# A change to a kernel

A Trainium2 kernel in Tile for eight cores. Each change is traced through the code before it is run; then its result is given, and at the end why.

## The inputs

From the reference program:

~~~python
D_MODEL = 2048
BATCH = 1
SEQ = 256
DEPTH = 2
GRID_W = 64
CTX_LEN = 256
MIX_WIDTH = D_MODEL
A_HEAD_DIM = 128
A_WIDTH = D_MODEL // 2
A_HEADS = A_WIDTH // A_HEAD_DIM
B_HEADS = 4
B_VAL_WIDTH = D_MODEL // 2
B_VAL_DIM = B_VAL_WIDTH // B_HEADS
B_KEY_WIDTH = B_VAL_WIDTH // 2
B_KEY_DIM = B_KEY_WIDTH // B_HEADS
GATE_RANK = 16
GLA_GATE_TEMP = 16.0
C_HEAD_DIM = 128
C_HEADS = D_MODEL // (2 * C_HEAD_DIM)
C_VAL_DIM = 2 * C_HEAD_DIM
Q_BLOCK = 128
CHUNK = 32
ROPE_BASE = 10000.0
EPS = 1e-6
N_EVEN = (DEPTH + 1) // 2
N_ODD = DEPTH // 2
EVEN_IN_WIDTH = 4 * A_WIDTH + 2 * B_KEY_WIDTH + B_VAL_WIDTH + 2 * GATE_RANK + MIX_WIDTH
ODD_IN_WIDTH = 4 * MIX_WIDTH
kernel_name = "hybrid_hgrn2_gla_diffattn_dit"
_drawn_inputs = setup_float32
def setup_float32(seed: int = 0) -> dict:
    key = jax.random.key(0)
    ks = jax.random.split(key, 20)
    f32 = jnp.float32
    D = D_MODEL
    def nrm(k, shape, scale):
        return jax.random.normal(k, shape, f32) * scale
    return {
        "x": nrm(ks[0], (BATCH, SEQ, D), 1.0),
        "c": nrm(ks[1], (BATCH, D), 1.0),
        "ctx": nrm(ks[2], (BATCH, CTX_LEN, D), 1.0),
        "c_ctx": nrm(ks[3], (D,), 1.0),
        "norm_gain": 1.0 + nrm(ks[4], (DEPTH, D), 0.02),
        "w_ada": nrm(ks[5], (DEPTH, D, 3 * D), 0.5 * D ** -0.5),
        "b_ada": nrm(ks[6], (DEPTH, 3 * D), 0.02),
        "lb_logits": nrm(ks[7], (DEPTH + 1, A_WIDTH), 0.1),
        "w_in_even": nrm(ks[8], (N_EVEN, D, EVEN_IN_WIDTH), D ** -0.5),
        "w_a2": nrm(ks[9], (N_EVEN, 2, GATE_RANK, B_KEY_WIDTH), GATE_RANK ** -0.5),
        "b_a2": nrm(ks[10], (N_EVEN, 2, B_KEY_WIDTH), 0.1),
        "a_out_gain": 1.0 + nrm(ks[11], (N_EVEN, A_HEAD_DIM), 0.02),
        "b_out_gain": 1.0 + nrm(ks[12], (N_EVEN, B_VAL_DIM), 0.02),
        "w_out_even": nrm(ks[13], (N_EVEN, MIX_WIDTH, D), MIX_WIDTH ** -0.5),
        "w_in_odd": nrm(ks[14], (N_ODD, D, ODD_IN_WIDTH), D ** -0.5),
        "q_norm_gain": 1.0 + nrm(ks[15], (N_ODD, C_HEAD_DIM), 0.02),
        "k_norm_gain": 1.0 + nrm(ks[16], (N_ODD, C_HEAD_DIM), 0.02),
        "lambda_qk": nrm(ks[17], (N_ODD, 4, C_HEAD_DIM), 0.1),
        "c_out_gain": 1.0 + nrm(ks[18], (N_ODD, C_VAL_DIM), 0.02),
        "w_out_odd": nrm(ks[19], (N_ODD, MIX_WIDTH, D), MIX_WIDTH ** -0.5),
    }
def setup_float32(seed=0):
    import zlib
    import numpy as np
    out = dict(_drawn_inputs(seed))
    spreads = {}
    factors = {'norm_gain': 7.25,
     'lb_logits': 8.0,
     'b_a2': 8.0,
     'a_out_gain': 8.0,
     'b_out_gain': 8.0,
     'q_norm_gain': 8.0,
     'k_norm_gain': 8.0,
     'c_out_gain': 8.0}
    for name, (base, spread) in spreads.items():
        noise = np.random.default_rng([zlib.crc32(name.encode()), seed]).standard_normal(out[name].shape)
        drawn = base * np.exp(spread * noise) if base else spread * noise
        out[name] = __import__('jax').numpy.asarray(drawn.astype(out[name].dtype))
    for name, factor in factors.items():
        out[name] = (out[name] * factor).astype(out[name].dtype)
    return out
def setup_inputs():
    return {k: jnp.asarray(v).astype(jnp.bfloat16) for k, v in setup_float32(0).items()}
~~~

## The kernel

This version passes the check below. Parts that the changes do not touch are left out, as marked.

~~~python
import numpy as np
import concourse.bass as bass
import concourse.tile as tile
from concourse import mybir
BF = mybir.dt.bfloat16
F32 = mybir.dt.float32
U16 = mybir.dt.uint16
F16 = mybir.dt.float16
F32R = mybir.dt.float32r
AF = mybir.ActivationFunctionType
OP = mybir.AluOpType
AX = mybir.AxisListType
MS = bass.MemoryType
KT = 16
SEG = 256
# ... lines 16 to 28 left out
def _tables():
    ident = np.eye(128)
    ones = np.ones((128, 128))
# ... lines 32 to 37 left out
    t = np.arange(SEG)
    cos = np.zeros((128, SEG))
    sin = np.zeros((128, SEG))
# ... lines 41 to 46 left out
    tab = np.concatenate([ident, ones, rot, cos, sin], axis=1).astype(np.float16)
    s = np.arange(128)[:, None]
    u = np.arange(128)[None, :]
    same = (s // 64) == (u // 64)
# ... lines 51 to 57 left out
def kernel(tc, ins, outs):
# ... lines 59 to 68 left out
    with ExitStack() as st:
        def pool(name, bufs=1, space=None):
            kw = dict(name=name, bufs=bufs)
# ... lines 72 to 74 left out
        const = pool("const")
        wp = pool("wp")
        big = pool("big")
        tmp = pool("tmp", 2)
        ps_mm = pool("ps_mm", 3, MS.PSUM)
        ps_s = pool("ps_s", 1, MS.PSUM)
        ps_t = pool("ps_t", 1, MS.PSUM)
# ... lines 82 to 93 left out
        def load(out_, in_, after=None):
# ... lines 95 to 103 left out
            hist.append(i)
        xs = [big.tile([128, 2, 2048], BF, name=f"xs{s}", tag="b8", bufs=4) for s in range(2)]
# ... lines 106 to 112 left out
        ones = tab[:, 128:256]
# ... lines 114 to 119 left out
        wada, wb = {}, {}
        bqk_off = pid * 512 - (pid // 2) * 896 + 4096
        vr = const.tile([46, 128], BF, name="vr")
        def load_ada(l, sec):
            w = wp.tile([128, KT, 256], BF, name=f"wada{l}{sec}", tag="wada", bufs=3)
# ... lines 125 to 129 left out
        def load_blk(slot, i, nm, off, parts=1):
            if i == 0:
                pair[slot] = wp.tile([128, 2, KT, 128], BF, name="we_" + nm, tag="wblk", bufs=5)
            w = pair[slot]
            n = KT // parts
            for q in range(parts):
                load(w[:, i, q * n:q * n + n], win_d[:, q * n:q * n + n, bass.ds(off, 128)])
            wb[nm] = w[:, i]
# ... lines 138 to 162 left out
        wz = const.tile([128, KT, 32], BF, name="wz")
# ... lines 164 to 172 left out
        load_blk(2, 1, "bv", pid * 128 + 5120)
# ... lines 174 to 176 left out
        load_blk(4, 0, "gA", pid * 128 + 6176)
        load_blk(4, 1, "gB", pid * 128 + 7200)
# ... lines 179 to 186 left out
        wo_e = wp.tile([128, KT, 256], BF, name="wo_e")
        load(wo_e[:], ins["w_out_even"].rearrange("l (kt p) c -> l p kt c", p=128)[0])
        def load_odd(nm, sec):
            w = wp.tile([128, KT, 256], BF, name=f"wo_{nm}", tag="wblk", bufs=5)
            load(w[:], wod_d[:, :, bass.ds(pid * 256 + sec * 2048, 256)])
            wb[nm] = w
# ... lines 193 to 206 left out
        def mm(o, l, r, a, b):
            return nc.tensor.matmul(o, lhsT=l, rhs=r, start=a, stop=b)
        def tt(o, a, b, op):
            return nc.vector.tensor_tensor(out=o, in0=a, in1=b, op=op)
# ... lines 211 to 214 left out
        def rsq(o, i, n):
            act(o, i, AF.Ln, bias=epsc[:, 0:1], scale=1.0 / n)
            act(o, o, AF.Exp, scale=-0.5)
        def logsig(x, n):
# ... lines 219 to 222 left out
            ls = tmp.tile([128, n], F32, name="ls_o", tag="ls_o")
            nc.vector.scalar_tensor_tensor(out=ls[:], in0=x, scalar=0.0, in1=a[:], op0=OP.min, op1=OP.subtract)
            return ls
        def sig_a(x, n):
            a = tmp.tile([128, n], F32, name="ls_a", tag="ls_a")
            act(a[:], x, AF.Abs)
            act(a[:], a[:], AF.Exp, scale=-1.0)
            act(a[:], a[:], AF.Ln, bias=1.0)
            return a
        def sig_b(x, n, a):
            ls = tmp.tile([128, n], F32, name="ls_o", tag="ls_o")
            nc.vector.scalar_tensor_tensor(out=ls[:], in0=x, scalar=0.0, in1=a[:], op0=OP.min, op1=OP.subtract)
            act(ls[:], ls[:], AF.Exp)
            return ls
        def sig(x, n):
            ls = logsig(x, n)
            act(ls[:], ls[:], AF.Exp)
            return ls
        turn = [0]
        def allgather(every, mine):
            turn[0] += 1
            with tc.collective(replica_groups=GROUP, shared_outs=[every], sems=1, stream=turn[0] % 3) as cc:
                (recv,) = cc.sems
                inc = cc.remote_dma_broadcast_einops(every, mine, remote_sem=recv, repeat="R p f -> S p R f")
                cc.wait_inc(recv, inc, acquire=[every])
        def mmacc(o, wt, rhs, last=True):
            for kt in range(KT):
                mm(o, wt[:, kt, :], rhs[:, kt, :], kt == 0, last and kt == KT - 1)
        scm = {(h, q): const.tile([128, 2, 2, 128], F32R, name=f"scm{h}{q}") for h in range(2) for q in range(2)}
        kim = [const.tile([128, 2, SEG], F32R, name=f"kim{h}") for h in range(2)]
# ... lines 253 to 256 left out
        zsb = [const.tile([128, SEG], F16, name=f"zsb{q}") for q in range(2)]
# ... lines 258 to 260 left out
        def silu_c():
            pvc = ps_t.tile([128, 32], F32, name="pvc", tag="t")
# ... lines 263 to 270 left out
        def ada_mm(l, sec, psv):
            for j in range(2):
                for kt in range(KT):
                    mm(psv[:, j, :], wada[l, sec][:, kt, j * 128:(j + 1) * 128], scb[:, kt::16], kt == 0, kt == KT - 1)
        def ada_sec(l, sec, out_, before=None):
            ps = ps_mm.tile([128, 2, 2], F32, name="adaps", tag="mm")
# ... lines 277 to 280 left out
            return tt(out_, ps[:], vt[:, b0:b0 + 7:6].unsqueeze(2).broadcast_to([128, 2, 2]), OP.add)
        xnT = [big.tile([128, KT, SEG], F16, name=f"xnT{s}", tag="b8", bufs=4) for s in range(2)]
        xr, xn_ = {}, {}
        def prep_sq(t, split):
# ... lines 285 to 287 left out
            r = tmp.tile([128, 1], F32, name="xr", bufs=4)
            if split == "dve":
                nc.vector.scalar_tensor_tensor(out=junk[:, :], in0=xt, scalar=1.0, in1=xt,
                                               op0=OP.mult, op1=OP.mult, accum_out=ss[:, 0:1])
            elif split:
                act(junk[:, 0:1152], xt[:, 0:1152], AF.Square, accum=ss[:, 0:1])
                nc.vector.scalar_tensor_tensor(out=junk[:, 1152:], in0=xt[:, 1152:], scalar=1.0, in1=xt[:, 1152:],
                                               op0=OP.mult, op1=OP.mult, accum_out=ss[:, 1:2])
                tt(ss[:, 0:1], ss[:, 0:1], ss[:, 1:2], OP.add)
            else:
                act(junk[:, :], xt, AF.Square, accum=ss[:, 0:1])
            rsq(r[:], ss[:, 0:1], 2048.0)
            xr[t] = r
        def prep_xn(t):
            xt = xs[t // 2][:, t % 2]
            xn = tmp.tile([128, 2048], F16, name="xn", tag="E")
            nc.vector.tensor_scalar(out=xn[:], in0=xt, scalar1=xr[t][:], scalar2=None, op0=OP.mult)
# ... lines 305 to 309 left out
        def prep_trm(t, g):
            xn = xn_[t]
            pool_, tag = (ps_u, "u") if t < 3 else ((ps_s, "s"), (ps_t, "t"))[g]
# ... lines 313 to 324 left out
        def warm(n, src=tab, w=512):
            pw = ps_s.tile([128, 512], F32, name="pw", tag="s")
            for _ in range(n):
# ... lines 328 to 335 left out
        pv = ps_t.tile([128, 46], F32, name="pv", tag="t")
# ... lines 337 to 342 left out
        allgather(adae[:], adam[:].rearrange("p a b c -> p (a b c)"))
# ... lines 344 to 349 left out
        for c in range(2):
            nc.vector.scalar_tensor_tensor(out=G0[:, :, c::2], in0=ev[:, :, 1, c::2], scalar=1.0, in1=ng, op0=OP.add, op1=OP.mult)
# ... lines 352 to 358 left out
        def small2():
            pv2 = ps_t.tile([128, 9], F32, name="pv2", tag="t")
            mm(pv2[:], vr2[:], ident[0:9, 0:9], True, True)
            nc.vector.tensor_copy(vt2[:], pv2[:])
            nc.vector.tensor_reduce(out=lbm[:, 0:1], in_=vt2[:, 0:3], axis=AX.X, op=OP.max, negate=True)
            act(lbm[:, 1:4], vt2[:, 0:3], AF.Exp, bias=lbm[:, 0:1])
            nc.vector.tensor_reduce(out=lbm[:, 4:5], in_=lbm[:, 1:4], axis=AX.X, op=OP.add)
            nc.vector.reciprocal(lbm[:, 4:5], lbm[:, 4:5])
            nc.vector.tensor_mul(lb[:, 0:1], lbm[:, 1:2], lbm[:, 4:5])
            nc.vector.tensor_scalar(out=lb[:, 1:2], in0=lb[:, 0:1], scalar1=-1.0, scalar2=1.0, op0=OP.mult, op1=OP.add)
            nc.vector.tensor_scalar(out=lb[:, 2:3], in0=lb[:, 0:1], scalar1=-1.0, scalar2=None, op0=OP.add)
        def adaln_h(xT, cond, on_act=True):
            for kt in range(KT):
                r, ci = kt // 2, (kt % 2) * 2 + cond
                if kt % 4 == 3:
                    nc.gpsimd.tensor_scalar(out=xT[:, kt, :], in0=xT[:, kt, :],
                                            scalar1=G0[:, r, ci:ci + 1], scalar2=SH0[:, r, ci:ci + 1],
                                            op0=OP.mult, op1=OP.add)
                elif kt % 4 == 1 and on_act:
                    act(xT[:, kt, :], xT[:, kt, :], AF.Identity, scale=G0[:, r, ci:ci + 1], bias=SH0[:, r, ci:ci + 1])
                else:
                    nc.vector.tensor_scalar(out=xT[:, kt, :], in0=xT[:, kt, :],
                                            scalar1=G0[:, r, ci:ci + 1], scalar2=SH0[:, r, ci:ci + 1],
                                            op0=OP.mult, op1=OP.add)
            return xT
        sh1m = const.tile([128, 6], F32, name="sh1m")
        Tst = {}
        carry = {}
        def decays(head, lf, scale, s):
            P = dec_P(lf)
            return dec_E(head, scale, *dec_D(head, P, s))
        def dec_P(lf):
            P = tmp.tile([128, 513], F32, name="P", tag="P")
            nc.vector.memset(P[:, 0:1], 0.0)
            nc.vector.tensor_tensor_scan(out=P[:, 1:513], data0=onec[:].broadcast_to([128, 512]), data1=lf, initial=0.0, op0=OP.mult, op1=OP.add)
            return P
        def dec_D(head, P, s):
            D = tmp.tile([128, 2, SEG], F32, name="D", tag="D", bufs=1)
            for d in range(2):
                lo = 1 if d == 0 else 256
                m0 = 32 + 256 * d
                tt(D[:, d].rearrange("p (c j) -> p c j", j=64), P[:, lo:lo + 256].rearrange("p (c j) -> p c j", j=64),
                   P[:, m0:m0 + 193:64].unsqueeze(2).broadcast_to([128, 4, 64]), OP.subtract)
            dl = tmp.tile([128, 2, 4], F32, name="dl")
            M = P[:, 0:512].rearrange("p (d c j) -> p d c j", d=2, j=64)[:, :, :, 32]
            tt(dl[:, :, 0:3], M[:, :, 1:4], M[:, :, 0:3], OP.subtract)
            if s == 0:
                cr = tmp.tile([128, 2], F32, name="cr", tag=f"cr{head}")
                tt(cr[:, 0:1], P[:, 256:257], P[:, 224:225], OP.subtract)
                tt(cr[:, 1:2], P[:, 288:289], P[:, 256:257], OP.subtract)
                carry[head] = cr
                nc.vector.memset(dl[:, :, 3:4], 0.0)
            else:
                cr = carry[head]
                tt(dl[:, 0, 3:4], P[:, 32:33], cr[:, 0:1], OP.add)
                nc.vector.scalar_tensor_tensor(out=dl[:, 1, 3:4], in0=P[:, 512:513], scalar=P[:, 480:481],
                                               in1=cr[:, 1:2], op0=OP.subtract, op1=OP.add)
            return D, dl
        def dec_E(head, scale, D, dl):
            E = tmp.tile([128, 4, SEG], F32, name="E", tag="E")
            act(E[:, 0::3, :], D[:], AF.Exp, scale=scale)
            act(E[:, 1:3, :], D[:], AF.Exp, scale=-scale)
            Ed = tmp.tile([128, 2, 4], F32, name="Ed", tag=f"Ed{head}")
            act(Ed[:], dl[:], AF.Exp, scale=scale)
            return E, Ed
        class Scan:
            def __init__(self, head, s):
                self.head, self.s = head, s
# ... lines 427 to 429 left out
            def ph1q(self, q, scale=None):
                self.qd = qd = tmp.tile([128, 2, SEG], F32R, name="qd", tag="qd")
                if scale is None:
                    tt(qd[:], q.broadcast_to([128, 2, SEG]), self.E[:, 0::2, :], OP.mult)
                else:
                    nc.vector.scalar_tensor_tensor(out=qd[:], in0=q.broadcast_to([128, 2, SEG]), scalar=scale, in1=self.E[:, 0::2, :],
                                                   op0=OP.mult, op1=OP.mult)
            def ph1k(self, k):
                self.ki = ki = tmp.tile([128, 2, SEG], F32R, name="ki", tag="ki")
                tt(ki[:], k, self.E[:, 1::2, :], OP.mult)
                if self.s == 0:
                    self.ph1b()
            def ph1b(self):
                head, ki = self.head, self.ki
                for d in range(2):
                    nc.gpsimd.tensor_copy(kim[head][:, d, :].rearrange("p (c h j) -> p h c j", c=4, h=2)[:, d],
                                   ki[:, d, :].rearrange("p (c h j) -> p h c j", c=4, h=2)[:, d])
            def ph2(self):
                qd, ki, head = self.qd, self.ki, self.head
                pk = ps_t.tile([128, 2, 2, 128], F32, name="pk", tag="t")
# ... lines 450 to 453 left out
                for d in range(2):
                    for t in range(2):
                        sl = slice(t * 128, t * 128 + 128)
                        for h in range(2):
                            kk = kim[head] if h == d else ki
# ... lines 459 to 461 left out
            def kt(self):
                self.kiT = tmp.tile([128, 2, 2, 128], F32R, name="kiT", tag="kiT", bufs=1)
                nc.scalar.copy(self.kiT[:], self.pk[:])
            def cp(self):
                head, pss = self.head, self.pss
                sc = scm[head, self.s]
                nc.vector.copy_predicated(out=sc[:].rearrange("p a b c -> p (a b c)"), mask=mask[:],
                                          data=pss[:].rearrange("p a b c -> p (a b c)"))
            def ph3(self):
                head, v, kiT, Ed = self.head, self.v, self.kiT, self.Ed
                self.pu = pu = [ps_u.tile([128, 2, 2, 128], F32, name="pu", tag="u") for h in range(2)]
                for d in range(2):
                    for t in range(2):
                        for h in range(2):
                            pr = slice(h * 64, h * 64 + 64)
                            mm(pu[h][:, d, t], kiT[pr, d, t, :], v[pr, t, :], True, True)
            def chain(self):
                head, pu, Ed = self.head, self.pu, self.Ed
                self.S = S = {}
                for i in range(4):
                    for d in range(2):
                        c = i if d == 0 else 3 - i
                        U = pu[c % 2][:, d, c // 2, :]
                        prev = Tst.get((head, d))
                        T = tmp.tile([128, 128], F32, name="T", tag=f"T{head}{d}")
                        if prev is None:
                            nc.vector.tensor_copy(T[:], U)
                        else:
                            if i == 0:
                                e = Ed[:, d, 3:4]
                            else:
                                ci = (c - 1) if d == 0 else c
                                e = Ed[:, d, ci:ci + 1]
                            Sb = tmp.tile([128, 128], F32R, name="Sb", tag=f"Sb{d}", bufs=4)
                            if d == 0 or head == 1:
                                nc.scalar.mul(Sb[:], prev[:], e)
                            else:
                                nc.gpsimd.tensor_scalar(out=Sb[:], in0=prev[:], scalar1=e, scalar2=None, op0=OP.mult)
                            S[d, c] = Sb
                            if not (self.s == 1 and i == 3):
                                nc.vector.scalar_tensor_tensor(out=T[:], in0=prev[:], scalar=e, in1=U, op0=OP.mult, op1=OP.add)
                        Tst[head, d] = T
            def ph4(self):
                head, v, qd, S, sc = self.head, self.v, self.qd, self.S, scm[self.head, self.s]
                self.po = po = (ps_o if head == 0 else ps_mm).tile([128, SEG], F32, name="po", tag=("o", "mm")[head])
                for t in range(2):
                    sl = slice(t * 128, t * 128 + 128)
                    todo = [(v[:, t, :], sc[:, d, t, :], sl) for d in range(2)]
                    for c in (2 * t, 2 * t + 1):
                        for d in range(2):
                            if (d, c) in S:
                                cs = slice(c * 64, c * 64 + 64)
                                todo.append((S[d, c][:], qd[:, d, cs], cs))
                    for i, (l, r, o) in enumerate(todo):
                        mm(po[:, o], l, r, i == 0, i == len(todo) - 1)
# ... lines 517 to 542 stand in the diff
        sc_ = {(h, s): Scan(h, s) for h in range(2) for s in range(2)}
        hT = [None, None]
        def vproj(s, nm):
            return vcopy(vmm(s, nm))
        def vmm(s, nm):
            pv_ = ps_mm.tile([128, 2, 128], F32, name="psV", tag="mm")
            for t in range(2):
                for kt in range(KT):
                    mm(pv_[:, t, :], hT[s][:, kt, t * 128:t * 128 + 128], wb[nm][:, kt, :], kt == 0, kt == KT - 1)
            return pv_
        def vcopy(pv_):
            v = tmp.tile([128, 2, 128], F32R, name="v", tag="v", bufs=4)
            nc.scalar.copy(v[:], pv_[:])
            return v
        def projFF(s):
            X = sc_[0, s]
            X.psA = ps_mm.tile([128, 512], F32, name="psA", tag="mm")
            mmacc(X.psA[:, 0:256], wb["ff"], hT[s])
        def lat_a():
            prep_xn(2)
            prep_sq(3, False)
            prep_xn(3)
        def lat_end():
            for t in (2, 3):
                prep_trm(t, 0)
                prep_trm(t, 1)
            for t in (2, 3):
                prep_trc(t, 0)
                prep_trc(t, 1)
            hT[1] = adaln_h(xnT[1], 0)
            small2()
            region.__exit__(None, None, None)
        def projFB(s):
            psA = sc_[0, s].psA
            mmacc(psA[:, 256:512], wb["fb"], hT[s])
        def chainA(s):
            X = sc_[0, s]
            psA = X.psA
# ... lines 581 to 583 left out
            lfA = tmp.tile([128, 512], F32, name="lfA", tag="D", bufs=1)
            act(lfA[:], sgA[:], AF.Ln, scale=omlb, bias=lb_)
            kA = tmp.tile([128, 2, SEG], F32, name="kA", tag=("kA", "qkB")[s], bufs=1)
            nc.vector.tensor_scalar(out=kA[:].rearrange("p a b -> p (a b)"), in0=sgA[:], scalar1=lbm1, scalar2=omlb,
                                    op0=OP.mult, op1=OP.add)
            X.E, X.Ed = decays(0, lfA[:], 1.0, s)
            X.kA = kA
        def projA2(s):
            X = sc_[0, s]
            psQ = ps_mm.tile([128, 256], F32, name="psQ", tag="mm")
            mmacc(psQ[:], wb["q"], hT[s])
            sg = sig(psQ[:], 256)
            qA = tmp.tile([128, SEG], F32, name="qA", tag="qA", bufs=1)
            nc.vector.tensor_mul(qA[:], psQ[:], sg[:])
            X.ph1(qA[:].unsqueeze(1), X.kA[:])
        def projA3(s):
            sc_[0, s].v = vproj(s, "ai")
        def zproj(s):
            psz = ps_mm.tile([128, 256], F32, name="psz", tag="mm")
            for i in range(4):
                for g in range(4):
                    mm(psz[32 * g:32 * g + 32, :], wz[:, 4 * i + g, :], hT[s][:, 4 * i + g, :], i == 0, i == 3)
            nc.vector.tensor_copy(zsb[s][:], psz[:])
        qkx = []
        qkm = tmp.tile([128, 2, SEG], F16, name="qkm", tag="omsg")
        def projQK(s):
            ps = ps_mm.tile([128, 256], F32, name="psK", tag="mm")
            mmacc(ps[:], wb["bqk"], hT[s])
            nc.scalar.copy(qkm[:, s], ps[:])
            if s == 1:
                qkx.append(big.tile([128, 8, 512], F16, name="qkx", tag="b8", bufs=4))
                allgather(qkx[0][:], qkm[:].rearrange("p a b -> p (a b)"))
        def psB_(s):
            psB = ps_mm.tile([128, 512], F32, name="psB", tag="mm")
            for d in range(2):
                mm(psB[:, d * 256:d * 256 + 256], wa2[:, d * 128:d * 128 + 128], zsb[s][:], True, False)
                mm(psB[:, d * 256:d * 256 + 256], ba2[:, d * 128:d * 128 + 128], ones[:, 0:1].broadcast_to([128, 256]), False, True)
            sc_[1, s].psB = psB
        def lsa(s):
            X = sc_[1, s]
            X.a = sig_a(X.psB[:], 512)
        def lsb(s):
# ... lines 626 to 632 stand in the diff
        def dE(s):
            X = sc_[1, s]
            X.E, X.Ed = dec_E(1, 1.0 / 16.0, *X.D)
        def qk_at(i, s):
            return qkx[0][:, bass.ds((pidv // 2) * 2 + i, 1), s * 256:s * 256 + 256]
        def projBk(s):
            sc_[1, s].ph1k(qk_at(1, s).broadcast_to([128, 2, SEG]))
        def projBq(s):
            sc_[1, s].ph1q(qk_at(0, s), 128.0 ** -0.5)
        gts = {}
        def gproj(s, hd, defer=False):
            ps = ps_mm.tile([128, 256], F32, name="psG", tag="mm")
            mmacc(ps[:], wb["gA" if hd == 0 else "gB"], hT[s])
# ... lines 646 to 651 stand in the diff
            if sgg is None:
                sgg = sig(ps[:], 256)
            g = tmp.tile([128, SEG], F32, name="gts", tag=f"gts{hd}")
            nc.vector.scalar_tensor_tensor(out=g[:], in0=ps[:], scalar=gains[hd], in1=sgg[:], op0=OP.mult, op1=OP.mult)
            gts[s, hd] = g
        omsg, og = {}, {}
        SCALE = 128.0 ** -0.5
        fsm = {}
        def fin_a(s):
            X = sc_[1, s]
            w = tmp.tile([128, 8, 2], F32, name="ssw")
            tt(w[:], X.sse, pm[:].unsqueeze(2).broadcast_to([128, 8, 2]), OP.mult)
            sm = tmp.tile([128, 2], F32, name="sm")
            nc.vector.tensor_reduce(out=sm[:], in_=w[:].rearrange("p r t -> p t r"), axis=AX.X, op=OP.add)
            rsq(sm[:], sm[:], 256.0)
            fsm[s] = sm
        def fin(s):
            msg, sm, X = omsg[s], fsm[s], sc_[1, s]
            pb = ps_mm.tile([128, SEG], F32, name="prb", tag="mm")
            for t in range(2):
                mm(pb[:, t * 128:t * 128 + 128], sm[:, t:t + 1].broadcast_to([128, 128]), identf[:], True, True)
            tt(msg[:, 256:512], X.on[:], pb[:], OP.mult)
        def send_og(s):
            msg = omsg[s]
            og[s] = big.tile([128, 8, 512], F16, name=f"og{s}", tag="b8", bufs=4)
            allgather(og[s][:], msg[:, 0:512])
        def gmul(s, hd):
            X = sc_[hd, s]
            if hd == 0:
                omsg[s] = tmp.tile([128, WMSG], F16, name="omsg", tag="omsg")
                nc.gpsimd.tensor_tensor(out=omsg[s][:, 0:256], in0=X.on[:], in1=gts[s, 0][:], op=OP.mult)
            else:
                tt(X.on[:], X.on[:], gts[s, 1][:], OP.mult)
        xoT = const.tile([128, 2, 512], BF, name="xoT")
        def own_x():
            for j in range(2):
                pt = ps_mm.tile([128, 4, 128], F32, name="xops", tag="mm")
# ... lines 689 to 695 left out
        def ada1():
            ada_sec(1, 0, sh1m[:, 2:6].rearrange("p (a b) -> p a b", a=2))
        def scale1():
            ada_sec(1, 1, G1[:])
            nc.vector.scalar_tensor_tensor(out=G1[:], in0=G1[:], scalar=1.0, in1=vt[:, 44:46].unsqueeze(2).broadcast_to([128, 2, 2]),
                                           op0=OP.add, op1=OP.mult)
        yg, eo = {}, {}
        def even_out(s, js=(0, 1), hook=None, at=0):
# ... lines 704 to 706 left out
            if s not in eo:
                msg = tmp.tile([128, WMSG], F16, name="ymsg", tag="omsg")
                sq = tmp.tile([128, 2, SEG], BF, name="sq1", tag="on0")
                eo[s] = (msg, sq)
            msg, sq = eo[s]
            for j in js:
                px = ps_mm.tile([128, SEG], F32, name="px", tag="mm")
                for kt in range(KT):
# ... lines 715 to 718 left out
                    mm(px[:], wo_e[:, kt, j * 128:j * 128 + 128], o[:, kt % 8, off:off + 256], kt == 0, kt == KT - 1)
                nc.vector.scalar_tensor_tensor(out=x1T[:, j, ts], in0=px[:], scalar=gate0[:, j, cond:cond + 1],
                                               in1=xoT[:, j, ts], op0=OP.mult, op1=OP.add)
                act(sq[:, j], x1T[:, j, ts], AF.Square)
                nc.vector.tensor_scalar(out=msg[:, j * 256:j * 256 + 256], in0=x1T[:, j, ts], scalar1=G1[:, j, cond:cond + 1],
                                        scalar2=None, op0=OP.mult)
        def send_y(s):
            msg, sq = eo[s]
            pn = ps_s.tile([128, 2], F32, name="pn", tag="s")
            for t in range(2):
                for j in range(2):
                    mm(pn[:, t:t + 1], sq[:, j, t * 128:t * 128 + 128], ones[:, 0:1], j == 0, j == 1)
            nc.vector.tensor_scalar(out=msg[:, 512:514], in0=pn[:], scalar1=1.0 / 2048.0, scalar2=None, op0=OP.mult)
            sent = nc.vector.scalar_tensor_tensor(out=msg[:, 514:516], in0=pn[:], scalar=1.0 / 2048.0, in1=msg[:, 512:514],
                                                  op0=OP.mult, op1=OP.subtract)
            yg[s] = big.tile([128, 8, WMSG], F16, name=f"yg{s}", tag="b8", bufs=4)
            allgather(yg[s][:], msg[:])
# ... lines 736 to 745 left out
        def bias(nm):
            pb = ps_mm.tile([128, 256], F32, name="pbias", tag="mm")
            for i in range(4):
                for g in range(4):
                    mm(pb[32 * g:32 * g + 32, :], SH1[:, 4 * i + g, :], wb[nm][:, 4 * i + g, :], i == 0, i == 3)
# ... lines 751 to 772 left out
        def rms1_b(s):
            ri = RI[s]
            pr = ps_t.tile([128, 256], F32, name="prr", tag="t")
# ... lines 776 to 782 left out
        kT = tmp.tile([128, 2, 512], F16, name="kT", tag="kiT", bufs=1)
        qT = const.tile([128, 2, SEG], F16, name="qT")
        vv = tmp.tile([128, 4, 256], F16, name="vv", tag="qkB", bufs=1)
        def proj_T(s, nm, j, hooks={}):
            h = Yv(yg[s])
            pk = ps_mm.tile([128, SEG], F32, name="pkk", tag="mm")
            for kt in range(KT):
                if kt in hooks:
                    hooks[kt]()
                mm(pk[:], wb[nm][:, kt, j * 128:j * 128 + 128], h[:, kt, :], kt == 0, False)
            mm(pk[:], brow[nm][:, j * 128:j * 128 + 128], rrow[s][:], False, True)
            return pk
        class Norm:
            def __init__(self, s, ps, gn, dst, rope):
                self.s, self.ps, self.gn, self.dst, self.rope = s, ps, gn, dst, rope
                self.sq = tmp.tile([128, SEG], BF, name="sqh", tag="on1")
                act(self.sq[:], ps[:], AF.Square)
            def a(self):
                pn = ps_u.tile([128, 256], F32, name="pnh", tag="u")
                mm(pn[:], ones, self.sq[:], True, False)
                mm(pn[:], ones, erow[self.s][:], False, True)
                r = tmp.tile([128, 256], F32, name="rh", tag="ls_o")
                act(r[:], pn[:], AF.Ln, scale=1.0 / 128.0)
                act(r[:], r[:], AF.Exp, scale=-0.5)
                self.kn = self.dst if not self.rope else tmp.tile([128, SEG], F16, name="kn", tag="gts1")[:]
                nc.vector.scalar_tensor_tensor(out=self.kn, in0=self.ps[:], scalar=self.gn, in1=r[:], op0=OP.mult, op1=OP.mult)
            def b(self):
                kn = self.kn
                pr = ps_u.tile([128, SEG], F32, name="pr", tag="u")
                mm(pr[:], rot, kn, True, True)
                t1 = tmp.tile([128, SEG], F32, name="t1", tag="P")
                nc.gpsimd.tensor_tensor(out=t1[:], in0=kn, in1=cosT, op=OP.mult)
                t2 = tmp.tile([128, SEG], F32, name="t2", tag="ls_a")
                tt(t2[:], pr[:], sinT, OP.mult)
                tt(self.dst, t1[:], t2[:], OP.add)
        def odd_v(s, t, hooks={}):
            h = Yv(yg[s])
            if True:
                pv2 = ps_mm.tile([128, 256], F32, name="pvv", tag="mm")
                for kt in range(KT):
                    if kt in hooks:
                        hooks[kt]()
                    mm(pv2[:], h[:, kt, t * 128:t * 128 + 128], wb["v"][:, kt, :], kt == 0, False)
                mm(pv2[:], rrow[s][:, t * 128:t * 128 + 128], brow["v"][:], False, True)
                act(vv[:, 2 * s + t, :], pv2[:], AF.Copy, scale=rcol[s][:, t:t + 1])
        x1n = tmp.tile([128, 2, 256], F32, name="x1n", tag="D", bufs=1)
# ... lines 829 to 831 left out
        def lam_gain():
            nc.vector.tensor_scalar(out=qgs[:], in0=qg, scalar1=SCALE, scalar2=None, op0=OP.mult)
            lp = tmp.tile([128, 2, 128], F32, name="lp", tag="ls_a")
            tt(lp[:], lq[:, 0::2, :], lq[:, 1::2, :], OP.mult)
            ld = const.tile([128, 4], F32, name="ld")
            nc.vector.tensor_reduce(out=ld[:, 0:2], in_=lp[:], axis=AX.X, op=OP.add)
            act(ld[:, 0:2], ld[:, 0:2], AF.Exp)
            tt(ld[:, 2:3], ld[:, 1:2], ld[:, 0:1], OP.subtract)
            nc.vector.tensor_scalar(out=nlam[:], in0=ld[:, 2:3], scalar1=-LAM_INIT, scalar2=None, op0=OP.add)
            nc.vector.tensor_scalar(out=cgain[:], in0=vt2[:, 7:9], scalar1=1.0 - LAM_INIT, scalar2=None, op0=OP.mult)
        def resid():
            p1 = ps_mm.tile([128, 2, 256], F32, name="p1", tag="mm")
            for t in range(2):
                for j in range(2):
                    nc.tensor.transpose(p1[:, t, j * 128:j * 128 + 128], x1T[:, j, 256 + t * 128:256 + t * 128 + 128], identf[:])
            nc.vector.tensor_copy(x1n[:], p1[:])
            pgb = ps_s.tile([128, 256], F32, name="pgb", tag="s")
            for j in range(2):
                mm(pgb[:, j * 128:j * 128 + 128], gate1[:, j, 0:1].broadcast_to([128, 128]), identf[:], True, True)
            nc.scalar.copy(g1b[:], pgb[:])
        hT[0] = adaln_h(xnT[0], 1, False)
        lat_a()
        projFF(0)
        lat_end()
        projFB(0)
        chainA(0)
        projFF(1)
        projFB(1)
        chainA(1)
        projA2(0)
        projQK(0)
        projQK(1)
        projA3(0)
        projA2(1)
        zproj(0)
        projA3(1)
        st.enter_context(tc.manual_schedule(engines={ET.DVE, ET.Activation}))
        A0, A1, B0, B1 = sc_[0, 0], sc_[0, 1], sc_[1, 0], sc_[1, 1]
        psB_(0)
        zproj(1)
        lsa(0)
        A0.ph2()
        A0.kt()
        lsb(0)
        A1.ph1b()
# ... lines 877 to 936 stand in the diff
        fin_a(0)
        B0.ph6()
        fin(0)
        send_og(0)
        sgg = sig_b(psg[:], 256, gsg)
        gact(1, 1, psg, sgg)
        gmul(1, 1)
        scale1()
        bias("k")
        bias("v")
        fin_a(1)
        fin(1)
        send_og(1)
        lam_gain()
        rms1_pre(0)
        even_out(0)
        even_out(1, (0,), lambda: send_y(0), 8)
        even_out(1, (1,))
        rms1_a(0)
        bias("oq")
        bias("og")
        y_sent = send_y(1)
        rms1_pre(1)
        wo_o = wp.tile([128, KT, 256], BF, name="wo_o", tag="wada", bufs=3)
        load(wo_o[:], ins["w_out_odd"].rearrange("l (kt p) c -> l p kt c", p=128)[0], after=y_sent)
        k00 = Norm(0, proj_T(0, "k", 0, {8: lambda: rms1_b(0)}), kg, kT[:, 0, 0:256], False)
        k01 = Norm(0, proj_T(0, "k", 1, {8: k00.a}), kg, kT[:, 1, 0:256], False)
        rms1_a(1)
        odd_v(0, 0, {8: k01.a})
        rms1_b(1)
# ... lines 967 to 971 left out
        def scores(t):
            tq = slice(t * 128, t * 128 + 128)
            for n in range(2):
                pool_, tag = ((ps_u, "u"), (ps_u, "u"), (ps_s, "s"), (ps_t, "t"))[2 * t + n]
# ... lines 976 to 978 left out
        def smax(t, n):
            nmx = tmp.tile([128, 1], F32, name="nmx", bufs=4)
            nc.vector.tensor_reduce(out=nmx[:], in_=PS[t, n][:], axis=AX.X, op=OP.max, negate=True)
            e = tmp.tile([128, 512], F16, name="e", tag=("qd", "ki")[n])
            sm = tmp.tile([128, 1], F32, name="sme", bufs=4)
            act(e[:], PS[t, n][:], AF.Exp, bias=nmx[:], accum=sm[:])
            SM[t, n] = (e, sm)
        def sdiag(t, n):
            e, sm = SM[t, n]
            rs = tmp.tile([128, 1], F32, name="rs", bufs=4)
            nc.vector.reciprocal(rs[:], sm[:])
            dg = tmp.tile([128, 128], F16, name="dgq", tag=f"dgq{n}")
            if n == 0:
                nc.vector.tensor_scalar(out=dg[:], in0=ident, scalar1=rs[:], scalar2=None, op0=OP.mult)
            else:
                nc.vector.tensor_scalar(out=dg[:], in0=ident, scalar1=rs[:], scalar2=nlam[:], op0=OP.mult, op1=OP.mult)
            SM[t, n] = (e, dg)
        ag, AT, DT = {}, {}, {}
        def diff_T(t):
            pd = ps_mm.tile([128, 4, 128], F32, name="pd", tag="mm")
# ... lines 999 to 1002 left out
            dT = tmp.tile([128, 4, 128], F16, name="dT", tag="v", bufs=4)
# ... lines 1004 to 1008 left out
        def attend(t):
            dT = DT[t]
            po = ps_u.tile([128, 2, 128], F32, name="poo", tag="u")
            for j in range(2):
                for kt in range(4):
                    mm(po[:, j, :], vv[:, kt, j * 128:j * 128 + 128], dT[:, kt, :], kt == 0, kt == 3)
            sq = tmp.tile([128, 2, 128], BF, name="sqo", tag="sqs")
            act(sq[:], po[:], AF.Square)
            pog = tmp.tile([128, 2, 128], F32, name="pog", tag="on1")
            tt(pog[:], po[:], gc[:, :, t * 128:t * 128 + 128], OP.mult)
            AT[t] = (pog, sq)
        def attend_b(t):
            pog, sq = AT[t]
            pn = ps_o.tile([128, 128], F32, name="pno", tag="o")
            for j in range(2):
                mm(pn[:], ones, sq[:, j, :], j == 0, j == 1)
            r = tmp.tile([128, 128], F32, name="ro")
            rsq(r[:], pn[:], 256.0)
            msg = tmp.tile([128, 2, 128], F16, name="amsg", tag="amsg")
            tt(msg[:], pog[:], r[:].unsqueeze(1).broadcast_to([128, 2, 128]), OP.mult)
            ag[t] = big.tile([128, 8, 256], F16, name=f"ag{t}", tag="b8", bufs=4)
            allgather(ag[t][:], msg[:].rearrange("p a b -> p (a b)"))
        gt = tmp.tile([128, 2, SEG], F32, name="gt", tag="E")
        gls = tmp.tile([128, 2, SEG], F32, name="gls", tag="E")
        def gate_pre(j):
            tt(gt[:, j], pg[j][:], rb1[:], OP.mult)
# ... lines 1035 to 1038 left out
        def gate_post(j):
            nc.vector.scalar_tensor_tensor(out=gls[:, j], in0=gt[:, j], scalar=0.0, in1=gls[:, j], op0=OP.min, op1=OP.subtract)
            act(gls[:, j], gls[:, j], AF.Exp)
            nc.gpsimd.tensor_tensor(out=gc[:, j], in0=gc[:, j], in1=gls[:, j], op=OP.mult)
        def gate_gain(j):
            nc.gpsimd.tensor_scalar(out=gc[:, j], in0=gt[:, j], scalar1=cgain[:, j:j + 1], scalar2=None, op0=OP.mult)
        gc = tmp.tile([128, 2, SEG], F32, name="gc", tag="kA", bufs=1)
        prb = ps_t.tile([128, 256], F32, name="prb1", tag="t")
        for t in range(2):
            mm(prb[:, t * 128:t * 128 + 128], rcol[1][:, t:t + 1].broadcast_to([128, 128]), identf[:], True, True)
        rb1 = tmp.tile([128, 256], F32, name="rb1", tag="rA", bufs=1)
# ... lines 1050 to 1085 left out
        for t in range(2):
            fm = tmp.tile([128, 256], BF, name="fm", tag="fm")
            for j in range(2):
                cs = slice(j * 128, j * 128 + 128)
                pf = ps_mm.tile([128, 128], F32, name="pf", tag="mm")
                for kt in range(KT):
                    mm(pf[:], ag[t][:, kt // 2, (kt % 2) * 128:(kt % 2) * 128 + 128], wo_o[:, kt, cs], kt == 0, kt == KT - 1)
                tf = tmp.tile([128, 128], F32, name="tf", tag="ro")
                tt(tf[:], pf[:], g1b[:, cs], OP.mult)
                tt(fm[:, cs], tf[:], x1n[:, t, cs], OP.add)
            fg = big.tile([128, 8, 256], BF, name=f"fg{t}", tag="b8", bufs=4)
            allgather(fg[:], fm[:])
            nc.sync.dma_start(out=out[0, t * 128:(t + 1) * 128, :].rearrange("p (r c) -> p r c", r=8), in_=fg[:])
~~~

## The check

Each version is built for the chip and then run in the instruction-level simulator with its race detector on. The run must end, and the outputs must be finite and agree with the reference within bounds. A version can fail by a data race, a semaphore race, a deadlock, NaN or inf, wrong values, a read of memory that it has not written, or a refusal by the build. The simulator fills memory that was never written with NaN and refuses most reads of bytes that still belong to an earlier tile. Tile gives a tile its slot at its first write; tiles of one tag take their slots in the order in which the code first writes them, while other ready work may be reordered; a deadlock over slots is found when the kernel is built.

## Change 1, to the kernel above

~~~diff
--- before.py
+++ after.py
@@ -517,26 +517,28 @@
             def sqr(self):
                 self.sq = sq = tmp.tile([128, SEG], BF, name="sq", tag="sqs")
                 act(sq[:], self.po[:], AF.Square)
+            def ph5n(self):
+                self.pn = pn = ps_t.tile([128, SEG], F32, name="psN", tag="t")
+                mm(pn[:], ones, self.sq[:], True, True)
+            def ph5r(self):
+                self.rA = rA = tmp.tile([128, SEG], F32, name="rA", tag="rA", bufs=1)
+                rsq(rA[:], self.pn[:], 128.0)
+            def ph5o(self):
+                self.on = on = tmp.tile([128, SEG], F32, name="on", tag=f"on{self.head}")
+                tt(on[:], self.po[:], self.rA[:], OP.mult)
             def ph5(self):
                 head, po, sq = self.head, self.po, self.sq
                 self.on = on = tmp.tile([128, SEG], F32, name="on", tag=f"on{head}")
-                if head == 0:
-                    pn = ps_mm.tile([128, SEG], F32, name="psN", tag="mm")
-                    mm(pn[:], ones, sq[:], True, True)
-                    rA = tmp.tile([128, SEG], F32, name="rA", tag="rA", bufs=1)
-                    rsq(rA[:], pn[:], 128.0)
-                    tt(on[:], po[:], rA[:], OP.mult)
-                else:
-                    pn = ps_mm.tile([128, 2], F32, name="psN", tag="mm")
-                    for t in range(2):
-                        mm(pn[:, t:t + 1], sq[:, t * 128:t * 128 + 128], ones[:, 0:1], True, True)
-                    w = 6 if self.s == 0 else 2
-                    ssm = sh1m if self.s == 0 else const.tile([128, 2], F32, name="ssm1")
-                    nc.vector.tensor_copy(ssm[:, 0:2], pn[:])
-                    self.sse_ = sse = const.tile([128, 8, w], F32, name=f"sse{self.s}")
-                    allgather(sse[:], ssm[:])
-                    self.sse = sse[:, :, 0:2]
-                    nc.vector.tensor_copy(on[:], po[:])
+                pn = ps_t.tile([128, 2], F32, name="psN", tag="t")
+                for t in range(2):
+                    mm(pn[:, t:t + 1], sq[:, t * 128:t * 128 + 128], ones[:, 0:1], True, True)
+                w = 6 if self.s == 0 else 2
+                ssm = sh1m if self.s == 0 else const.tile([128, 2], F32, name="ssm1")
+                nc.vector.tensor_copy(ssm[:, 0:2], pn[:])
+                self.sse_ = sse = const.tile([128, 8, w], F32, name=f"sse{self.s}")
+                allgather(sse[:], ssm[:])
+                self.sse = sse[:, :, 0:2]
+                nc.vector.tensor_copy(on[:], po[:])
             def ph6(self):
                 if self.s == 0:
                     nc.vector.tensor_copy(SH1[:, :, 0:2].rearrange("p (r j) c -> p r j c", j=2), self.sse_[:, :, 2:6].rearrange("p r (j c) -> p r j c", j=2))
@@ -626,7 +628,10 @@
             X = sc_[1, s]
             ls = tmp.tile([128, 512], F32, name="ls_o", tag="ls_o")
             nc.vector.scalar_tensor_tensor(out=ls[:], in0=X.psB[:], scalar=0.0, in1=X.a[:], op0=OP.min, op1=OP.subtract)
-            X.P = dec_P(ls[:])
+            X.ls = ls
+        def lsP(s):
+            X = sc_[1, s]
+            X.P = dec_P(X.ls[:])
         def dD(s):
             X = sc_[1, s]
             X.D = dec_D(1, X.P, s)
@@ -646,6 +651,29 @@
             if defer:
                 return ps
             gact(s, hd, ps)
+        fq = []
+        fps = {}
+        def queue_v(s):
+            def one(t, kt):
+                if (t, kt) == (0, 0):
+                    fps["v", s] = ps_mm.tile([128, 2, 128], F32, name="psV", tag="mm")
+                mm(fps["v", s][:, t, :], hT[s][:, kt, t * 128:t * 128 + 128], wb["bv"][:, kt, :], kt == 0, kt == KT - 1)
+            def two(t, kt):
+                one(t, kt)
+                one(t, kt + 1)
+            for t in range(2):
+                for kt in range(0, KT, 2):
+                    fq.append(lambda t=t, kt=kt: two(t, kt))
+        def queue_g(s, hd):
+            def one(kt):
+                if kt == 0:
+                    fps[s, hd] = ps_mm.tile([128, 256], F32, name="psG", tag="mm")
+                mm(fps[s, hd][:], wb["gA" if hd == 0 else "gB"][:, kt, :], hT[s][:, kt, :], kt == 0, kt == KT - 1)
+            for kt in range(KT):
+                fq.append(lambda kt=kt: one(kt))
+        def fill(n):
+            for _ in range(n):
+                fq.pop(0)()
         def gsig(ps):
             return sig_b(ps[:], 256, sig_a(ps[:], 256))
         def gact(s, hd, ps, sgg=None):
@@ -877,60 +905,83 @@
         A0.cp()
         psB_(1)
         A0.ph3()
-        lsa(1)
         pv0 = vmm(0, "bv")
         A0.chain()
+        lsa(1)
+        ada1()
+        lsP(0)
         dD(0)
         B0.v = vcopy(pv0)
         A1.ph2()
         A1.kt()
         dE(0)
+        queue_v(1)
+        queue_g(0, 0)
+        queue_g(0, 1)
+        queue_g(1, 0)
+        queue_g(1, 1)
+        fill(8)
         A0.ph4()
         A1.ph3()
         A0.sqr()
         lsb(1)
+        A1.cp()
         projBk(0)
         projBq(0)
-        A1.cp()
-        A0.ph5()
-        pv1 = vmm(1, "bv")
-        B1.v = vcopy(pv1)
+        A0.ph5n()
+        A0.ph5r()
+        fill(8)
         A1.chain()
+        A0.ph5o()
         B0.ph2()
+        B0.kt()
+        B1.v = vcopy(fps["v", 1])
+        B0.cp()
+        lsP(1)
+        dD(1)
+        fill(8)
         A1.ph4()
-        B0.kt()
-        dD(1)
-        B0.cp()
+        B0.ph3()
+        dE(1)
         A1.sqr()
-        B0.ph3()
-        pgA0 = gproj(0, 0, True)
-        dE(1)
+        fill(4)
+        A1.ph5n()
+        fill(4)
         B0.chain()
         projBk(1)
         B1.ph1b()
         projBq(1)
-        A1.ph5()
-        gact(0, 0, pgA0, gsig(pgA0))
-        gmul(0, 0)
-        ada1()
+        A1.ph5r()
+        fill(4)
         B0.ph4()
         B0.sqr()
+        sA0 = sig_a(fps[0, 0][:], 256)
+        fill(4)
+        B0.ph5()
         B1.ph2()
-        B0.ph5()
         B1.kt()
+        A1.ph5o()
+        sA0 = sig_b(fps[0, 0][:], 256, sA0)
         B1.cp()
-        pgB0 = gproj(0, 1, True)
-        gact(0, 1, pgB0, gsig(pgB0))
-        gmul(0, 1)
+        gact(0, 0, fps[0, 0], sA0)
+        gmul(0, 0)
+        fill(4)
         B1.ph3()
-        pgA1 = gproj(1, 0, True)
+        fill(4)
         B1.chain()
+        sB0 = gsig(fps[0, 1])
+        fill(12)
         B1.ph4()
         B1.sqr()
-        gact(1, 0, pgA1, gsig(pgA1))
-        psg = gproj(1, 1, True)
+        gact(0, 1, fps[0, 1], sB0)
+        gmul(0, 1)
+        fill(10)
         B1.ph5()
+        sA1 = gsig(fps[1, 0])
+        gact(1, 0, fps[1, 0], sA1)
         gmul(1, 0)
+        fill(10)
+        psg = fps[1, 1]
         own_x()
         gsg = sig_a(psg[:], 256)
         ada_sec(0, 2, gate0[:])
~~~

### Trace

1. Hunks in order.
 - `Scan`: the head-0 half of `ph5` becomes `ph5n`, `ph5r` and `ph5o`. Its `psN` moves from tag "mm" to `ps_t` tag "t" (one slot), and the head-1 `psN` moves too.
 - `lsb` stores `X.ls`, and `dec_P` moves to the new `lsP`.
 - `fq`, `fps`, `queue_v`, `queue_g` and `fill` issue the bv/gA/gB matmuls piecemeal into "mm" (three slots).
 - The schedule section is reordered: `ada1` is earlier, `lsa(1)` later, and the gates, `ph5` pieces and fills are interleaved. DVE and Activation keep code order under `manual_schedule`.

2. Does the queue come out even? `queue_v(1)` appends 2 x 8 = 16 entries of two matmuls, and four `queue_g` calls append 16 each, 80 in all. The fills are 8+8+8+4+4+4+4+4+4+12+10+10 = 80, so `fq.pop(0)` never meets an empty list.
 - Entries 1-16 (two fills of 8) complete `fps["v",1]`, and `vcopy(fps["v", 1])` comes after the second.
 - Entries 17-32 (8+4+4) complete (0,0), ahead of `sig_a(fps[0, 0][:], 256)`.
 - Entries 33-48 (4+4+4+4) complete (0,1), ahead of `gsig(fps[0, 1])`.
 - Then 12 plus the first 4 of the next 10 complete (1,0), ahead of `gsig(fps[1, 0])`. The remaining 6+10 complete (1,1), ahead of `psg = fps[1, 1]`.
 The lambdas bind `t=t, kt=kt`. In `two`, kt runs 0..14 and reaches 15 through `kt + 1`, so stop falls at kt 15.

3. Can splitting the accumulation spoil the sums? `psV` holds two groups in one 2 KiB bank, t=0 then t=1. The Trainium skill's PSUM page says a first matmul clears only the bank's written bits, not its data, and t=0 has finished by then. Each `psG` group has a bank to itself while `po`, `pk` and `pu` occupy others, so no foreign first matmul lands between kt 7 and kt 8.

4. "mm" with three slots, first writes in code order.
 - `psB` of s=0, released by `lsb(0)`; `psz`, by the copy to `zsb[1]`.
 - `psB` of s=1, held until `lsb(1)`; `pv0`, until `vcopy(pv0)`; `adaps`, until `ada1`'s closing tt. These are three live, and the tt needs neither of the others.
 - `fps["v",1]`: beside psB1 only, since pv0 and adaps have earlier readers.
 - fps(0,0): after `lsb(1)` and the vcopy. fps(0,1) is second, and B0's `po` third.
 - fps(1,0): `gact(0, 0, fps[0, 0], sA0)` and `B0.ph5` (its `tensor_copy(on[:], po[:])`) precede `fill(12)`, so only fps(0,1) is live.
 - B1's `po`: third beside (0,1) and (1,0).
 - fps(1,1): opened inside the first `fill(10)`, after `gact(0, 1, ...)` frees (0,1). Three are live again.
 - `own_x`: (1,0) and B1's `po` are gone by then.
 No first write needs a reader that comes later in code order, so no slot cycle forms here.

5. "t" with one slot. The order is A0 pk, A1 pk, A0 psN, B0 pk, A1 psN, B0 psN, B1 pk, B1 psN. Their last readers are `A0.kt`, `A1.kt`, `A0.ph5r`, `B0.kt`, `A1.ph5r`, B0's `nc.vector.tensor_copy(ssm[:, 0:2], pn[:])`, `B1.kt` and B1's copy. Each stands in code before the next first write. `A1.ph5n` needs `B0.kt`: on ACT that precedes `dE(1)` and `A1.sqr`, and waits only on `B0.ph2`. B0.ph2 needs `A0.ph5r` and B0's qd and ki, which are ahead as well. No cycle.

6. "o" and "u". If "o" has a single slot, A1's `po` needs A0's released. A0's last reader is `tt(on[:], self.po[:], self.rA[:], OP.mult)` in `A0.ph5o`, which precedes `A1.ph4`. A1's `po` is then held until `A1.ph5o`, and B heads use "mm", so no B head waits on it. The pool declarations for u and o are left out. Even with two u slots, each `ph3` follows the previous `chain`: A0.chain/A1.ph3, A1.chain/B0.ph3, B0.chain/B1.ph3.

7. SBUF tags under delayed reads.
 - rA (one buffer): `A1.ph5r` writes after `A0.ph5o` reads.
 - ls_o (two): `lsb(0)`'s tile is read by `lsP(0)` before `lsb(1)` writes; `lsP(1)` reads before `sig_b(fps[0, 0])`.
 - ls_a (two): lsa(0), lsa(1), then fps(0,0), each consumed before the second next.
 - D (one): `dD(1)` waits on `dE(0)`, earlier on ACT, and `dE(1)` follows `dD(1)`.
 - kiT (one): `A1.kt` after `A0.ph3`, `B0.kt` after `A1.ph3`, `B1.kt` after `B0.ph3`.
 - qd (two): `projBq(0)` after `A0.ph4`, `projBq(1)` after `A1.ph4`.
 - Sb0/Sb1 (four): A0 makes 3 per direction and A1 4, and `A1.chain` follows `A0.ph4`. `B0.chain` follows `A1.ph4`, `B1.chain` follows `B0.ph4`.
 - sqs (two): `B0.sqr` follows `A0.ph5n`; `B1.sqr` follows `A1.ph5n`.
 No new tag is made, so space is unchanged.

8. "s" and the masks: `A1.cp` precedes `B0.ph2`, and `B0.cp` precedes `B1.ph2`. The allocation of `pss` is left out. `kim[1]` is rewritten by `B1.ph1b`, after `B0.ph2` in code, and Tile tracks that write-after-read.

9. Is `sh1m` whole when B0 sends it? `ada1` writes columns 2:6 early, then `B0.ph5` writes 0:2, then `allgather(sse[:], ssm[:])`. All six are written, and `ph6` reads later. The order of the collectives (sse0, sse1, og0) is as before.

10. `ada1` now stands ahead of the second bv projection and gA. Could its weight be stuck behind a load waiting on those? Its "wada" slot and load order lie in left-out lines. It already preceded `ada_sec(0, 2, gate0[:])`, so its order against that user is unchanged. The loads queued around it cannot be seen, so a small doubt remains, with no printed line that makes a cycle.

11. Names and data: `X.ls` is set in `lsb` before `lsP`; `self.pn` and `self.rA` before their readers. `A1.ph5o` sets `on` before `gmul(1, 0)`, `A0.ph5o` before `gmul(0, 0)`, and `B0.ph5` before `gmul(0, 1)`. `gact(0, 0, fps[0, 0], sA0)` passes the finished sigmoid as `sgg`. `ph5` is now called only for B0 and B1, matching its body. PSUM is read by ACT and DVE only, at most one PSUM tensor per DVE instruction: `ph5o` takes po from PSUM and rA from SBUF.

12. Weighing: the fill counts, slot lifetimes and read orders all hold on the printed lines. The riskiest new access is the single "t" slot shared by `ph5n` and `pk`, closed by `B0.kt()` standing before `A1.ph5n()` and `A1.ph5r()` before `B0.ph5()`. The residual risk is the early `ada1` against unseen loads. The forecast is that the version passes.

Verdict before the run: it passes the check (chance of passing: 80 in 100).

### Result

The version passed the check.

## Why change 1 passed

A near version deadlocked:

~~~text
concourse.bass_interp.DeadlockException: Deadlock detected!
Tile psN_1294 (needed by I-1295, InstMatmult from kernel.py::208) is waiting for a slot of tag 'mm' of pool 'ps_mm' (bufs=3); all of that tag's slots are held by po_1258, psG_1129, psG_1217.
If the tiles on a line above must be live at the same time, raise bufs= for their tag or give some of them another tag.
Core 0, ins I-1296, InstMatmult from kernel.py::208 deadlocked waiting for instruction I-1295, InstMatmult from kernel.py::208 to start in instruction I-1296
Core 0, ins I-1297, InstTensorCopy from kernel.py::535 deadlocked waiting for instruction I-1295, InstMatmult from kernel.py::208 to complete in instruction I-1297
[cut]
~~~

From that version to this one (the hunks that bear on the fault; 2 others are left out):

~~~diff
--- before.py
+++ after.py
@@ -518,24 +518,26 @@
                 self.sq = sq = tmp.tile([128, SEG], BF, name="sq", tag="sqs")
                 act(sq[:], self.po[:], AF.Square)
+            def ph5n(self):
+                self.pn = pn = ps_t.tile([128, SEG], F32, name="psN", tag="t")
+                mm(pn[:], ones, self.sq[:], True, True)
+            def ph5r(self):
+                self.rA = rA = tmp.tile([128, SEG], F32, name="rA", tag="rA", bufs=1)
+                rsq(rA[:], self.pn[:], 128.0)
+            def ph5o(self):
+                self.on = on = tmp.tile([128, SEG], F32, name="on", tag=f"on{self.head}")
+                tt(on[:], self.po[:], self.rA[:], OP.mult)
             def ph5(self):
                 head, po, sq = self.head, self.po, self.sq
                 self.on = on = tmp.tile([128, SEG], F32, name="on", tag=f"on{head}")
-                if head == 0:
-                    pn = ps_mm.tile([128, SEG], F32, name="psN", tag="mm")
-                    mm(pn[:], ones, sq[:], True, True)
-                    rA = tmp.tile([128, SEG], F32, name="rA", tag="rA", bufs=1)
-                    rsq(rA[:], pn[:], 128.0)
-                    tt(on[:], po[:], rA[:], OP.mult)
-                else:
-                    pn = ps_mm.tile([128, 2], F32, name="psN", tag="mm")
-                    for t in range(2):
-                        mm(pn[:, t:t + 1], sq[:, t * 128:t * 128 + 128], ones[:, 0:1], True, True)
-                    w = 6 if self.s == 0 else 2
-                    ssm = sh1m if self.s == 0 else const.tile([128, 2], F32, name="ssm1")
-                    nc.vector.tensor_copy(ssm[:, 0:2], pn[:])
-                    self.sse_ = sse = const.tile([128, 8, w], F32, name=f"sse{self.s}")
-                    allgather(sse[:], ssm[:])
-                    self.sse = sse[:, :, 0:2]
-                    nc.vector.tensor_copy(on[:], po[:])
+                pn = ps_t.tile([128, 2], F32, name="psN", tag="t")
+                for t in range(2):
+                    mm(pn[:, t:t + 1], sq[:, t * 128:t * 128 + 128], ones[:, 0:1], True, True)
+                w = 6 if self.s == 0 else 2
+                ssm = sh1m if self.s == 0 else const.tile([128, 2], F32, name="ssm1")
+                nc.vector.tensor_copy(ssm[:, 0:2], pn[:])
+                self.sse_ = sse = const.tile([128, 8, w], F32, name=f"sse{self.s}")
+                allgather(sse[:], ssm[:])
+                self.sse = sse[:, :, 0:2]
+                nc.vector.tensor_copy(on[:], po[:])
             def ph6(self):
                 if self.s == 0:
@@ -941,39 +945,41 @@
         dE(1)
         A1.sqr()
-        fill(8)
+        fill(4)
+        A1.ph5n()
+        fill(4)
         B0.chain()
-        A1.ph5()
         projBk(1)
         B1.ph1b()
         projBq(1)
-        fill(6)
-        ada1()
+        A1.ph5r()
+        fill(4)
         B0.ph4()
         B0.sqr()
         sA0 = sig_a(fps[0, 0][:], 256)
+        fill(4)
+        B0.ph5()
         B1.ph2()
         B1.kt()
-        fill(2)
-        B0.ph5()
+        A1.ph5o()
+        sA0 = sig_b(fps[0, 0][:], 256, sA0)
         B1.cp()
-        sA0 = sig_b(fps[0, 0][:], 256, sA0)
-        fill(6)
-        B1.ph3()
         gact(0, 0, fps[0, 0], sA0)
         gmul(0, 0)
-        fill(2)
+        fill(4)
+        B1.ph3()
+        fill(4)
         B1.chain()
         sB0 = gsig(fps[0, 1])
-        fill(16)
+        fill(12)
+        B1.ph4()
+        B1.sqr()
         gact(0, 1, fps[0, 1], sB0)
         gmul(0, 1)
-        B1.ph4()
-        B1.sqr()
-        fill(4)
+        fill(10)
         B1.ph5()
         sA1 = gsig(fps[1, 0])
         gact(1, 0, fps[1, 0], sA1)
         gmul(1, 0)
-        fill(12)
+        fill(10)
         psg = fps[1, 1]
         own_x()
~~~

The riskiest place is `B0.ph5`. By then tag "mm" (three slots) holds `fps[0, 0]`, `fps[0, 1]` and B0's `po`. The fills before it are 8+8+8+4+4+4+4 = 40, so (0,1) has 8 of its 16 entries. None can be released yet: `gact(0, 0, fps[0, 0], sA0)` comes later in DVE's code order, (0,1) is unfinished, and `po` is released by `nc.vector.tensor_copy(on[:], po[:])`, behind the copy of `pn`.

What keeps this right is `pn = ps_t.tile([128, 2], F32, name="psN", tag="t")`. The sum takes the "t" slot, whose previous user, A1's `psN`, is last read in `A1.ph5r`, earlier in the code.

The near version took a fourth "mm" tile there. Its message names `psN_1294` waiting while `po_1258`, `psG_1129` and `psG_1217` hold all three, and a TensorCopy waiting on the matmul. That is likely B0's `ph5`: if ids follow code order, `po` came after both `psG`. At `B1.ph5` `po` would fall between them. There the near order also fills "mm" with (1,0), `po` and (1,1), so it would likely hang too (not run).

The deciding rule comes from the message and the code: when all of a tag's slots are held, a tile's first write waits until a holder of its tag is released, and DVE and Activation keep code order.

On a chip. No chip run of this version is shown, and a pass in the simulator leaves that open.

The trace in hindsight. The forecast was right. Steps 4 and 5 decided it: step 4 finds "mm" full at B0's `po` and again at fps(1,1), and step 5 shows `psN` on "t" always follows an earlier last read. The fill count of 80 and its split recount correctly. Step 5 has one false phrase: B0.kt "waits only on B0.ph2". `kiT` has `bufs=1`, so it also waits for `A1.ph3`'s reads, as step 7 says; `A1.ph3` is earlier, so no cycle follows. The pass settles step 10's doubt over the early `ada1` and its unseen loads, as far as the simulator goes. Steps 6, 8 and 10 rested in part on left-out lines: the pools "o" and "u", the allocation of `pss`, and the "wada" loads.

To carry over. When matmul groups are spread as fillers between other work, list the PSUM tiles of their tag still open at each first write, and check that every needed release stands earlier in the code order of the engines kept in order.
